# A change to a kernel

A Trainium2 kernel in raw Bass. Each change is traced through the code before it is run; then its result is given, and at the end why.

## The inputs

From the reference program:

~~~python
D_MODEL = 1024
BATCH = 1
SEQ = 256
DEPTH = 1
N_HEADS = 16
HEAD_DIM = 64
ATTN_W = N_HEADS * HEAD_DIM
Q_BLOCK = 128
LRU_W = D_MODEL
N_LRU_BLOCKS = 16
LRU_BLOCK = LRU_W // N_LRU_BLOCKS
CONV_W = 4
LRU_C = 8.0
N_BRANCHES = 2
IN_COLS = 3 * ATTN_W + N_HEADS + 2 * LRU_W + N_BRANCHES * D_MODEL
SPLITS = (ATTN_W, 2 * ATTN_W, 3 * ATTN_W, 3 * ATTN_W + N_HEADS,
          3 * ATTN_W + N_HEADS + LRU_W, 3 * ATTN_W + N_HEADS + 2 * LRU_W)
N_EXPERTS = 32
TOP_K = 4
D_EXPERT = D_MODEL
SWIGLU_ALPHA = 1.702
SWIGLU_LIMIT = 7.0
EXPERT_BLOCK = 256
RMS_EPS = 1e-6
kernel_name = "hybrid_fox_rglru_moe_block"
_drawn_inputs = setup_inputs
def setup_inputs(seed: int = 0) -> dict:
    key = jax.random.key(seed)
    ks = jax.random.split(key, 24)
    L, D, E, I = DEPTH, D_MODEL, N_EXPERTS, D_EXPERT
    nrm = lambda k, shape, s: jax.random.normal(k, shape, jnp.float32) * s
    u = jax.random.uniform(ks[9], (L, LRU_W), jnp.float32, 0.9, 0.999)
    p = u ** (1.0 / LRU_C)
    return {
        "x": nrm(ks[0], (BATCH, SEQ, D), 1.0),
        "norm1_scale": 1.0 + nrm(ks[1], (L, D), 0.02),
        "w_in": nrm(ks[2], (L, D, IN_COLS), D ** -0.5),
        "f_bias": 2.0 + nrm(ks[3], (L, N_HEADS), 0.5),
        "gate_bias": nrm(ks[4], (L, N_BRANCHES * D), 0.02),
        "conv_w": nrm(ks[5], (L, CONV_W, LRU_W), CONV_W ** -0.5),
        "conv_b": nrm(ks[6], (L, LRU_W), 0.02),
        "rg_wa": nrm(ks[7], (L, N_LRU_BLOCKS, LRU_BLOCK, LRU_BLOCK), LRU_BLOCK ** -0.5),
        "rg_ba": nrm(ks[8], (L, N_LRU_BLOCKS, LRU_BLOCK), 0.02),
        "rg_wx": nrm(ks[10], (L, N_LRU_BLOCKS, LRU_BLOCK, LRU_BLOCK), LRU_BLOCK ** -0.5),
        "rg_bx": nrm(ks[11], (L, N_LRU_BLOCKS, LRU_BLOCK), 0.02),
        "rg_lambda": jnp.log(p / (1.0 - p)),
        "w_attn_proj": nrm(ks[12], (L, ATTN_W, D), ATTN_W ** -0.5),
        "w_rec_proj": nrm(ks[13], (L, LRU_W, D), LRU_W ** -0.5),
        "w_out": nrm(ks[14], (L, D, D), D ** -0.5),
        "norm2_scale": 1.0 + nrm(ks[15], (L, D), 0.02),
        "router_w": nrm(ks[16], (L, D, E), D ** -0.5),
        "router_b": nrm(ks[17], (L, E), 0.01),
        "moe_w1": nrm(ks[18], (L, E, D, 2 * I), D ** -0.5),
        "moe_b1": nrm(ks[19], (L, E, 2 * I), 0.02),
        "moe_w2": nrm(ks[20], (L, E, I, D), I ** -0.5),
        "moe_b2": nrm(ks[21], (L, E, D), 0.02),
        "final_norm_scale": 1.0 + nrm(ks[22], (D,), 0.02),
    }
def setup_inputs(seed=0):
    import zlib
    import numpy as np
    out = dict(_drawn_inputs(seed))
    spreads = {}
    factors = {'gate_bias': 10.237,
     'rg_ba': 15.421,
     'rg_bx': 10.443,
     'moe_b1': 5.281,
     'moe_b2': 6.088,
     'final_norm_scale': 22.706}
    for name, (base, spread) in spreads.items():
        noise = np.random.default_rng([zlib.crc32(name.encode()), seed]).standard_normal(out[name].shape)
        drawn = base * np.exp(spread * noise) if base else spread * noise
        out[name] = __import__('jax').numpy.asarray(drawn.astype(out[name].dtype))
    for name, factor in factors.items():
        out[name] = (out[name] * factor).astype(out[name].dtype)
    return out
~~~

## The kernel

This version passes the check below. Parts that the changes do not touch are left out, as marked.

~~~python
import concourse.bass as bass
from concourse import mybir
from contextlib import ExitStack
fp32 = mybir.dt.float32
fp32r = mybir.dt.float32r
i32 = mybir.dt.int32
u32 = mybir.dt.uint32
ALU = mybir.AluOpType
ACT = mybir.ActivationFunctionType
AXX = mybir.AxisListType.X
P = 128
T = 256
TT = T // P
D = 1024
DC = D // P
HEADS = 16
DH = 64
PAIRS = HEADS // 2
CONV = 4
E = 32
TOPK = 4
EP = E // 2
CAP = 64
# ... lines 24 to 29 left out
NEG = -1.0e30
NOT_HERE = -1000.0
GELU_A = 0.044715
GELU_C = 0.7978845608028654
NB = 512
R = 6
SLOT = 4096
# ... lines 37 to 43 stand in the diff
Y0 = X0 + D
G0 = Y0 + D
CH_X, CH_Q, CH_K, CH_V, CH_Y, CH_G, CH_AP, CH_RP, CH_O = 0, 2, 4, 6, 8, 10, 14, 16, 18
MIX_CHUNKS = 20
# ... lines 48 to 54 stand in the diff
G0_PAIR, G1_PAIR = 5, 4
G0_ROUND, G1_ROUND = 1 + EP * G0_PAIR + 2, 1 + EP * G1_PAIR + 2
def build(nc, x, norm1_scale, w_in, f_bias, gate_bias, conv_w, conv_b, rg_wa, rg_ba, rg_wx, rg_bx,
          rg_lambda, w_attn_proj, w_rec_proj, w_out, norm2_scale, router_w, router_b,
          moe_w1, moe_b1, moe_w2, moe_b2, final_norm_scale, out):
    ctx = ExitStack()
    with ctx:
        def sb(name, shape, dt=fp32):
            return ctx.enter_context(nc.sbuf_tensor(name, shape, dt))
        def sem(name):
            return ctx.enter_context(nc.semaphore(name))
        def place(name, before_, shape):
            with ExitStack() as held:
                if before_:
                    held.enter_context(nc.sbuf_tensor(name + "_before", [P, before_], fp32))
                return held.enter_context(nc.sbuf_tensor(name, shape, fp32r))
# ... lines 71 to 73 left out
        ring = sb("ring", [P, R, SLOT])
        ROW = 2048
# ... lines 76 to 82 left out
        arena = sb("arena", [P, 12, ROW])
        def row(n):
            return arena[:, n, :]
# ... lines 86 to 89 left out
        xs = by_token(row(0))
# ... lines 91 to 110 left out
        xn2 = by_token(row(2))
        xn2T = by_chan(row(1))
        yS = row(1)[:, 0:1024]
# ... lines 114 to 123 left out
        selGT = r6[:, 512:768].rearrange("p (t s) -> p t s", t=TT)
# ... lines 125 to 129 left out
        posm = r6[:, 1472:1544].rearrange("p (t e) -> p t e", t=TT)
        top8 = r6[:, 1544:1560].rearrange("p (t k) -> p t k", t=TT)
        idx8 = r6[:, 1560:1576].rearrange("p (t k) -> p t k", t=TT).bitcast(u32)
# ... lines 133 to 174 stand in the diff
        full = [sem(f"full{i}") for i in range(4)]
        free = [sem(f"free{i}") for i in range(4)]
        pv_full, f_full, gates_full, scores_full = sem("pv_full"), sem("f_full"), sem("gates_full"), sem("scores_full")
        pt_full, o_full = sem("pt_full"), sem("o_full")
        logits_full, pos_full = sem("logits_full"), sem("pos_full")
        b1_used, hidden_full, y_full = sem("b1_used"), sem("hidden_full"), sem("y_full")
        g_full = [sem("g0_full"), sem("g1_full")]
        act_step = sem("act_step")
        xnH_ready, high, recH_ready, mergedH_ready = sem("xnH_ready"), sem("high"), sem("recH_ready"), sem("mergedH_ready")
# ... lines 184 to 190 stand in the diff
        ms_ready, xn_ready, pvT_ready, sp_ready = sem("ms_ready"), sem("xn_ready"), sem("pvT_ready"), sem("sp_ready")
        negc_ready, xc_ready, lru_m, h_ready = sem("negc_ready"), sem("xc_ready"), sem("lru_m"), sem("h_ready")
        scores_read, negmx_ready, probs_ready = sem("scores_read"), sem("negmx_ready"), sem("probs_ready")
        gelu_lin, rec_ready = sem("gelu_lin"), sem("rec_ready")
        mask_ready, rounds_ready = sem("mask_ready"), sem("rounds_ready")
        scatter_empty = sem("scatter_empty")
# ... lines 197 to 203 stand in the diff
        def wait_mix_chunk_used(eng, n):
            b, before_ = use(U_O + 2 + n - CH_O if n >= CH_O else U_X + 2 * n + 1)
            eng.wait_ge(full[b], before_ + 1)
        def wait_mix_half_used(eng, n, h):
            if CH_V <= n < CH_V + 2:
                wait_mix_chunk_used(eng, n)
            else:
                b, before_ = use(U_X + 2 * n + h)
                eng.wait_ge(full[b], before_ + 1)
        def chunk(n):
            return ring[:, n % RAW, :].rearrange("p (k n) -> p k n", k=DC)
        def w_high(n):
# ... lines 216 to 221 stand in the diff
        def split_low(eng, engine, u, done):
            eng.wait_ge(high, u + 1)
            n, c = u // 2, half_cols(u)
            engine.tensor_tensor(w_low(n)[:, :, c], chunk(n)[:, :, c], w_high(n)[:, :, c], ALU.subtract) \
                  .then_inc(done, 1)
        def further_rounds(eng, body):
            eng.wait_ge(rounds_ready, 1)
# ... lines 229 to 234 left out
        def _(sp_):
# ... lines 236 to 239 left out
            def rows(first, count, src):
# ... lines 241 to 255 left out
            for first, col, count in ((CH_X, X0, 2), (CH_Q, Q0, 2), (CH_K, K0, 2), (CH_V, V0, 2),
# ... lines 257 to 259 left out
                if first == CH_X:
                    sp_.wait_ge(wbd_zero, 1)
                    for g, w in enumerate((rg_wa, rg_wx)):
                        for b in range(2):
                            sp_.dma_start(wbd[b * 64:(b + 1) * 64, g, :, b * 64:(b + 1) * 64],
                                          w[0].rearrange("(c b) i j -> b i c j", b=2)[b]).then_inc(wbd_in, 16)
            for first, w in ((CH_AP, w_attn_proj), (CH_RP, w_rec_proj), (CH_O, w_out)):
# ... lines 267 to 281 stand in the diff
                if j < W1_CHUNKS - 1:
                    sp_.wait_ge(w1_used, g * (W1_CHUNKS - 1) + (j + 1))
                elif j == W1_CHUNKS - 1:
                    sp_.wait_ge(hidden_full, g * 4 + 4)
                elif j < PAIR_CHUNKS - 1:
# ... lines 287 to 324 stand in the diff
            def link(ins):
                step[0] += 1
                ins.then_inc(pool_step, 1)
                pool.wait_ge(pool_step, step[0])
            pl = nc.gpsimd
            link(pl.memset(ident[:], 0.0))
            pl.affine_select(out=ident[:], in_=ident[:], compare_op=ALU.not_equal, fill=1.0, base=0,
# ... lines 332 to 337 stand in the diff
            for j in (0, 2):
                pl.affine_select(out=causal[:, j, :], in_=causal[:, j, :], compare_op=ALU.is_ge,
                                 fill=NEG, base=0, pattern=[[-1, P]], channel_multiplier=1) \
                  .then_inc(consts_ready, 1)
            pl.iota(slot_no[:], pattern=[[1, CAP]], base=0, channel_multiplier=0,
                    allow_small_or_imprecise_dtypes=True).then_inc(consts_ready, 1)
            pl.iota(expert_no[:], pattern=[[1, E]], base=0, channel_multiplier=0,
                    allow_small_or_imprecise_dtypes=True).then_inc(consts_ready, 1)
# ... lines 346 to 356 stand in the diff
            def gelu_arg_out(n):
                c = slice(2 * n, 2 * n + 2)
                b, before_ = use(U_Y + n)
                pool.wait_ge(free[b], before_ + 1)
                pool.wait_ge(h_ready, DC)
                pl.tensor_tensor(gtmp[:, c, :], yT[:, c, :], yT[:, c, :], ALU.mult).then_inc(gelu_sq, 1)
                pool.wait_ge(gelu_lin, n + 1)
                pl.tensor_tensor(gtmp[:, c, :], gtmp[:, c, :], yT[:, c, :], ALU.mult).then_inc(gelu_arg, 1)
# ... lines 365 to 376 left out
            def gate_round(r):
                with pool.Fori(0, EP) as i:
                    g = pool.snap(i + r * EP)
                    for j in range(2):
                        c = slice(j * NB, (j + 1) * NB)
                        pool.wait_ge(sig_ready, g * 2 + (j + 1))
                        pool.wait_ge(act_ready, g * 2 + 1)
                        pl.tensor_tensor(gated[:, c], glu[:, c], sig[:, c], ALU.mult) \
# ... lines 385 to 390 stand in the diff
            def split(u):
                pe.wait_ge(low_odd if u % 2 else low_even, u // 2 + 1)
            def mm3(out_, stationary, moving, start, stop):
                mm(out_, stationary[0], moving[0], start=start, stop=False)
                mm(out_, stationary[0], moving[1], start=False, stop=False)
                return mm(out_, stationary[1], moving[0], start=False, stop=stop)
            xn_parts = (xnH, xnL)
            pe.wait_ge(ident_ready, 1)
# ... lines 399 to 458 left out
            for n in range(4):
                half, t = n // 2, n % 2
# ... lines 461 to 468 left out
            def scores(p):
                if p == 0:
                    pe.wait_ge(negc_ready, 1)
                    for n in range(4):
                        pe.wait_ge(free[use(U_K + n)[0]], use(U_K + n)[1] + 1)
                else:
# ... lines 475 to 481 stand in the diff
                        rows = slice(DH * a, DH * (a + 1))
                        last = mm(bank[4 + a][:, t * P:t * P + (t + 1) * P], qT[rows, p, t * P:(t + 1) * P],
                                  kT[rows, p, 0:(t + 1) * P], start=False, stop=(t == 0))
# ... lines 485 to 493 left out
            def values(p, a):
                h = 2 * p + a
                rows = slice(DH * a, DH * (a + 1))
# ... lines 497 to 546 left out
            for n in range(4):
                t, half = n // 2, n % 2
                b, before_ = use(U_O + n)
                if n == 3:
                    transposed2(0)
                for h in range(2):
                    split(2 * (CH_O + half) + h)
# ... lines 554 to 564 stand in the diff
            pe.wait_ge(mask_ready, 2)
            mm(bank[7][:, E:2 * E], before[:], mask[:, 1, :], start=False, stop=True)
            mm(bank[7][:, 2 * E:3 * E], ones[:], mask[:, 0, :], start=True, stop=False)
            mm(bank[7][:, 2 * E:3 * E], ones[:], mask[:, 1, :], start=False, stop=True).then_inc(pos_full, 1)
            def gather(number):
                pe.wait_ge(sel_ready, number)
                for j in range(2):
                    for c in range(4):
                        for t in range(TT):
                            last = mm(G[j][:, c * P:(c + 1) * P],
# ... lines 575 to 585 stand in the diff
                if not isinstance(r, int):
                    pe.wait_ge(g_free[0], u0)
                    pe.wait_ge(g_free[1], u1)
                gather(r * (EP + 1) + 1)
                with pe.Fori(0, EP) as i:
# ... lines 591 to 609 stand in the diff
                                s = slice(e * CAP, (e + 1) * CAP)
                                last = mm(H[b][s, :], xgT[:, k, s], w[:, e, b * NB:(b + 1) * NB],
                                          start=False, stop=(k == W1_CHUNKS - 1))
                            if k == W1_CHUNKS - 1:
                                last.then_inc(hidden_full, 1)
# ... lines 615 to 624 stand in the diff
                        last = tr(G[0][:, t * P:(t + 1) * P], selG[:, t, :], ident[:])
                    last.then_inc(g_full[0], 1)
                    for j in range(2):
                        pe.wait_ge(act_ready, g * 2 + (j + 2))
                        if j == 0:
                            pe.wait_ge(g_free[1], a1 + 3)
                        else:
                            pe.wait_ge(g_free[0], a0 + 4)
                        for c in range(4):
                            last = tr(G[1 - j][:, c * P:(c + 1) * P],
                                      actS[:, (4 * j + c) * P:(4 * j + c + 1) * P], ident[:])
                        last.then_inc(g_full[1 - j], 1)
# ... lines 637 to 648 stand in the diff
                        for kk in range(2):
                            k = 2 * m + kk
                            for half in range(2):
                                for e in range(2):
                                    s = slice(e * CAP, (e + 1) * CAP)
                                    last = mm(Y[half][s, :], actT[:, k, s], w[:, e, kk, half * NB:(half + 1) * NB],
                                              start=False, stop=(k == DC - 1))
                                if k == DC - 1:
# ... lines 657 to 674 stand in the diff
        def _(act):
            step = [0]
            fn = nc.scalar.activation
            def link(ins):
                step[0] += 1
                ins.then_inc(act_step, 1)
                act.wait_ge(act_step, step[0])
# ... lines 682 to 691 left out
            for n in (0, 2):
                b, before_ = use(U_XNT + n)
                act.wait_ge(full[b], before_ + 1)
                for c in range(2):
                    last = fn(xnT[:, 2 * n + c, :], bank[b][:, c * T:(c + 1) * T], ACT.Copy,
                              scale=pvT[:, PV_N1 + 2 * n + c:PV_N1 + 2 * n + c + 1])
# ... lines 698 to 725 left out
            def gates(c):
# ... lines 727 to 731 left out
                fn(ixT[:, c, :], z[:, T:2 * T], ACT.Tanh, bias=pvH[:, PV_BX + c:PV_BX + c + 1],
                   scale=0.5).then_inc(gates_read, 1)
                link(fn(uT[:, c, :], aT[:, c, :], ACT.Tanh, bias=sp[:, 1, c:c + 1], scale=sp[:, 1, c:c + 1]))
                fn(aT[:, c, :], aT[:, c, :], ACT.Exp, bias=sp[:, 2, c:c + 1],
                   scale=sp[:, 2, c:c + 1]).then_inc(lru_u, 1)
# ... lines 737 to 744 left out
            for n in range(4):
                half, t = n // 2, n % 2
# ... lines 747 to 762 left out
            for s in range(12):
# ... lines 764 to 766 left out
                if s < PAIRS:
                    for a in range(2):
                        act.wait_ge(negmx_ready, 2 * s + a + 1)
                        for t in range(2):
                            cols = slice(t * P, t * P + (t + 1) * P)
# ... lines 772 to 792 left out
                if 1 <= s <= 4:
                    n = s - 1
                    act.wait_ge(gelu_arg, n + 1)
                    fn(gtmp[:, 2 * n:2 * n + 2, :], gtmp[:, 2 * n:2 * n + 2, :], ACT.Tanh,
                       scale=GELU_C).then_inc(gelu_tanh, 1)
                if 0 <= p < PAIRS:
                    act.wait_ge(o_full, p + 1)
                    fn(attnH[:, p, :], bank[7][:, 0:T], ACT.Copy).then_inc(o_read, 1)
                if 1 <= s <= 4:
                    c = slice(2 * (s - 1), 2 * (s - 1) + 2)
                    act.wait_ge(rec_ready, s)
                    fn(recH[:, c, :], hT[:, c, :], ACT.Copy).then_inc(recH_ready, 1)
                split_high(2 * CH_Y + s + 4)
            for n in range(4):
                split_high(2 * CH_AP + n + 4)
            wait_mix_chunk_used(act, CH_AP + 1)
# ... lines 809 to 815 stand in the diff
                act.wait_ge(summed, n + 1)
                fn(mergedH[:, c, :], gA[:, c, :], ACT.Copy).then_inc(mergedH_ready, 1)
            def xn2T_out(t):
                b, before_ = use(U_XNT2 + 2 * t)
                act.wait_ge(full[b], before_ + 1)
                fn(xn2T[:, 0:4, t * P:(t + 1) * P], bank[b][:, :].rearrange("p (c t) -> p c t", c=4),
                   ACT.Copy).then_inc(free[b], 1)
            root(1, 0)
# ... lines 824 to 829 stand in the diff
                   accum_out=rout[:, 2 + t:3 + t]).then_inc(top_exp, 1)
            def gather_out(uses):
                for j in range(2):
                    act.wait_ge(g_full[j], uses[j] + 1)
                    fn(xgT[:, 4 * j:4 * j + 4, :], G[j][:, :].rearrange("p (c s) -> p c s", c=4),
                       ACT.Copy).then_inc(g_free[j], 1)
            def expert_round(r):
                u0, u1 = r * G0_ROUND, r * G1_ROUND
                gather_out((u0, u1))
                with act.Fori(0, EP) as i:
                    g = act.snap(i + r * EP)
                    a0 = u0 + 1 + i * G0_PAIR
                    a1 = u1 + 1 + i * G1_PAIR
# ... lines 843 to 850 left out
                    for j in range(2):
                        act.wait_ge(g_full[1 - j], (a1 + 4) if j == 0 else (a0 + 5))
                        fn(actT[:, 4 * j:4 * j + 4, :], G[1 - j][:, :].rearrange("p (c s) -> p c s", c=4),
                           ACT.Copy).then_inc(g_free[1 - j], 1)
                    act.wait_ge(y_full, g * 2 + 1)
                    fn(yS[:, 0:NB], Y[0][:, :], ACT.Copy).then_inc(y0_out, 1)
            expert_round(0)
            further_rounds(act, expert_round)
            for t in range(TT):
# ... lines 860 to 868 stand in the diff
            v = nc.vector
            def link(ins):
                step[0] += 1
                ins.then_inc(dve_step, 1)
                dve.wait_ge(dve_step, step[0])
            def half(n):
                return slice(n * NB, (n + 1) * NB)
            def square_sum(t, h):
                link(v.tensor_tensor_reduce(out=squares[:, t, half(h)], in0=xs[:, t, half(h)], in1=xs[:, t, half(h)],
                                            scale=1.0, scalar=0.0, op0=ALU.mult, op1=ALU.add,
# ... lines 879 to 882 left out
            def inv_rms(k, t):
                dve.wait_ge(std_ready, TT * k + t + 1)
                link(v.reciprocal(stat[:, 2 * TT + t:2 * TT + t + 1], stat[:, TT + t:TT + t + 1]))
                return stat[:, 2 * TT + t:2 * TT + t + 1]
# ... lines 887 to 909 left out
            for n in range(4):
                dve.wait_ge(xnH_ready, n + 1)
                c = slice(2 * n, 2 * n + 2)
                v.tensor_tensor(xnL[:, c, :], xnT[:, c, :], xnH[:, c, :], ALU.subtract).then_inc(xnL_ready, 1)
# ... lines 914 to 917 left out
            low(2)
            dve.wait_ge(f_l, 1)
            link(v.tensor_scalar(ftmp[:, T:2 * T], bank[4][0:HEADS, 0:T], fb[:, 0:1], 0.0, ALU.add, ALU.min))
# ... lines 921 to 927 stand in the diff
                                     ALU.mult, ALU.add))
                for j in range(1, CONV):
                    ins = v.scalar_tensor_tensor(xc[:, c, :], xp[:, c, j:j + T], w[j], xc[:, c, :], ALU.mult, ALU.add)
# ... lines 931 to 967 left out
            link(v.tensor_tensor(row(5), row(4), row(5), ALU.mult))
            for c in range(DC):
                v.tensor_tensor_scan(hT[:, c, :], aT[:, c, :], ixT[:, c, :], 0.0, ALU.mult, ALU.add).then_inc(h_ready, 1)
            low(2 * CH_V + 6)
# ... lines 972 to 978 stand in the diff
                        dve.wait_ge(pt_full, 2 * (p - 2) + a + 1)
                    for t in range(2):
                        cols = slice(t * P, t * P + (t + 1) * P)
                        m = 2 * a + t
                        last = v.tensor_tensor_reduce(
                            out=probs[:, q, a, cols], in0=bank[4 + a][:, cols],
# ... lines 985 to 990 left out
                for a in range(2):
                    dve.wait_ge(exp_ready, 4 * p + 2 * a + 2)
                    link(v.reciprocal(den[:, q, 2 * a:2 * a + 2], den[:, q, 2 * a:2 * a + 2]))
                    for t in range(2):
                        cols = slice(t * P, t * P + (t + 1) * P)
# ... lines 996 to 1041 left out
            def x1(t):
# ... lines 1043 to 1050 left out
                inv = inv_rms(1, t)
# ... lines 1052 to 1054 left out
            def xn2T_out(t):
                b, before_ = use(U_XNT2 + 2 * t + 1)
                dve.wait_ge(full[b], before_ + 1)
                v.tensor_copy(xn2T[:, 4:8, t * P:(t + 1) * P], bank[b][:, :].rearrange("p (c t) -> p c t", c=4)) \
                 .then_inc(free[b], 1)
            def choose(t):
# ... lines 1061 to 1063 left out
                link(v.max_index(out=idx8[:, t, :], in_max=top8[:, t, :], in_values=lg[:, t, :]))
                v.tensor_scalar(rout[:, t:t + 1], top8[:, t, 0:1], -1.0, None, ALU.mult).then_inc(top_neg, 1)
                link(v.tensor_copy(idxf[:, t, :], idx8[:, t, :]))
                link(v.tensor_tensor(oneh[:, t], expert_no[:, :].unsqueeze(1).to_broadcast([P, TOPK, E]),
# ... lines 1068 to 1074 stand in the diff
            xn2T_out(0)
            x1(1)
            choose(0)
# ... lines 1078 to 1082 left out
            v.tensor_scalar(posm[:, :, 0:E], posm[:, :, 0:E], NOT_HERE, None, ALU.add).then_inc(posm_ready, 1)
# ... lines 1084 to 1100 left out
            def expert_round(r):
                u0, u1 = r * G0_ROUND, r * G1_ROUND
                if not isinstance(r, int):
                    dve.wait_ge(g_free[0], u0)
                    dve.wait_ge(g_free[1], u1)
                    v.tensor_scalar(posm, posm, -float(CAP), None, ALU.add).then_inc(posm_ready, 1)
                dve.wait_ge(posm_ready, r + 1)
                v.tensor_tensor(sel4, numbers, of_pair(posm, 0), ALU.is_equal).then_inc(sel_ready, 1)
                if isinstance(r, int):
                    link(v.memset(yS, 0.0))
# ... lines 1111 to 1123 stand in the diff
                    a1 = u1 + 1 + i * G1_PAIR
                    i2 = i * 2
                    dve.wait_ge(g_full[0], a0)
                    dve.wait_ge(g_full[1], a1)
                    v.tensor_tensor(selG4, numbers, of_pair(posm, i2), ALU.is_equal).then_inc(slots_eq, 1)
                    dve.wait_ge(slots_eq, g + 1)
                    v.tensor_tensor(selG4, selG4, of_pair(gateE, i2), ALU.mult).then_inc(selG_ready, 1)
                    v.tensor_tensor(sel4, numbers, of_pair(posm, i2 + 2), ALU.is_equal).then_inc(sel_ready, 1)
                    for j in range(2):
# ... lines 1133 to 1136 left out
                        v.tensor_scalar(lin[:, c], H[2 + j][:, :], -LIMIT, LIMIT, ALU.max, ALU.min) \
                         .then_inc(lin_ready, 1)
                    for j in range(2):
                        c = slice(j * NB, (j + 1) * NB)
                        dve.wait_ge(gated_ready, g * 2 + (j + 2))
                        dve.wait_ge(lin_ready, g * 2 + (j + 2))
                        v.scalar_tensor_tensor(actS[:, c], lin[:, c], 1.0, gated[:, c], ALU.add, ALU.mult) \
                         .then_inc(act_ready, 1)
# ... lines 1145 to 1162 stand in the diff
def kernel(**inputs):
    import numpy as np
    import concourse.bacc as bacc
# ... lines 1166 to 1176 left out
~~~

## The check

Each version is built for the chip and then run in the instruction-level simulator with its race detector on. The run must end, and the outputs must be finite and agree with the reference within bounds. A version can fail by a data race, a semaphore race, a deadlock, NaN or inf, wrong values, a read of memory that it has not written, or a refusal by the build. The simulator fills memory that was never written with NaN and refuses most reads of bytes that still belong to an earlier tile.

## Change 1, to the kernel above

~~~diff
--- before.py
+++ after.py
@@ -37,7 +37,7 @@
 RAW = 3
 HI = 3
 LOW_X = 5
-SLOT_ORDER = (5, 2, 0, 3, 1, 4)
+SLOTS = 8
 Q0, K0, V0 = 0, D, 2 * D
 F0 = 3 * D
 X0 = F0 + HEADS
@@ -48,7 +48,7 @@
 W1_CHUNKS = DC
 W2_CHUNKS = DC // 2
 PAIR_CHUNKS = W1_CHUNKS + W2_CHUNKS
-assert PAIR_CHUNKS == 2 * R
+SLOT_OF = [(5, 7, 2, 6, 0, 3, 1, 4)[j % SLOTS] for j in range(PAIR_CHUNKS)]
 U_XNT, U_X, U_Q, U_K, U_V, U_Y, U_G, U_AP, U_RP, U_O, U_XNT2 = 0, 4, 8, 12, 16, 20, 24, 32, 36, 40, 44
 MIX_USES = 48
 PV_N1, PV_CW, PV_CB, PV_BA, PV_BX, PV_LAM, PV_GB, PV_ROWS = 0, 8, 40, 48, 56, 64, 72, 88
@@ -133,42 +133,44 @@
         idxf = r6[:, 1576:1592].rearrange("p (t k) -> p t k", t=TT)
         gk = r6[:, 1592:1600].rearrange("p (t k) -> p t k", t=TT)
         rout = r6[:, 1600:1632]
-        b1s = row(9)[0:2, :]
-        b2s = row(10)[0:2, 0:D]
-        rw = row(10)[:, D:D + DC * E].rearrange("p (k e) -> p k e", k=DC)
-        rb = row(10)[:, D + DC * E:D + DC * E + E]
         n2b = row(11)[:, 0:D]
-        fnb = row(11)[:, D:2 * D]
+        fnb = row(11)[:, 0:D]
+        b1s = row(11)[0:8, D:D + NB]
+        b2s = row(11)[32:36, D:D + NB]
+        rw = row(11)[:, D + NB:D + NB + DC * E].rearrange("p (k e) -> p k e", k=DC)
+        rb = row(11)[:, D + NB + DC * E:D + NB + DC * E + E]
         ident = sb("ident", [P, P])
         causal = sb("causal", [P, 3, P])
         before = sb("before", [P, P])
         ones = sb("ones", [P, P])
         slot_no = sb("slot_no", [P, CAP])
         expert_no = sb("expert_no", [P, E])
-        halves = sb("halves", [2, P])
         pvT = sb("pvT", [P, PV_ROWS])
         pvH = sb("pvH", [P, PV_ROWS])
         sp = sb("sp", [P, 3, DC])
         fb = sb("fb", [HEADS, 1])
-        negc = sb("negc", [HEADS, T + P])
+        negc_parts = ctx.enter_context(nc.sbuf_tensor("negc_parts", [DH, T + P], fp32r))
+        head_rows = ctx.enter_context(nc.sbuf_tensor("head_rows", [DH, HEADS], fp32r))
         stat = sb("stat", [P, 3 * TT])
         sumsq = sb("sumsq", [P, TT, 2])
         eps = sb("eps", [P, 1])
         probs = sb("probs", [P, 2, 2, 3 * P])
         ftmp = probs[0:HEADS, :, :, :].rearrange("p a b c -> p (a b c)")
+        negc = ftmp[:, 2 * T:2 * T + T + P]
         mx = sb("mx", [P, 2, 4])
         den = sb("den", [P, 2, 4])
         pT = sb("pT", [P, 2, 3 * P])
         rounds_i = sb("rounds_i", [P, 1], i32)
         bank = [ctx.enter_context(nc.psum_tensor(f"bank{i}", [P, NB], fp32)) for i in range(8)]
         H, G, Y = bank[0:4], bank[4:6], bank[6:8]
-        slot_full = [sem(f"slot_full{i}") for i in range(R)]
+        slot_full = [sem(f"slot_full{i}") for i in range(SLOTS)]
         x_in, wf_in, pv_in, fb_in = [sem("x0_in"), sem("x1_in")], sem("wf_in"), sem("pv_in"), sem("fb_in")
-        wbd_in, rw_in, rb_in, norms_in = sem("wbd_in"), sem("rw_in"), sem("rb_in"), sem("norms_in")
+        wbd_in, rw_in, rb_in, norms_in, final_in = sem("wbd_in"), sem("rw_in"), sem("rb_in"), sem("norms_in"), sem("final_in")
         b1_full, b2_full, out_done = sem("b1_full"), sem("b2_full"), sem("out_done")
         ident_ready, consts_ready, pool_step = sem("ident_ready"), sem("consts_ready"), sem("pool_step")
         low_odd = sem("low_odd")
-        recL_ready = sem("recL_ready")
+        recL_ready, scaled = sem("recL_ready"), sem("scaled")
+        rows_zero = sem("rows_zero")
         wbd_zero, xp_zero, eps_ready = sem("wbd_zero"), sem("xp_zero"), sem("eps_ready")
         gelu_sq, gelu_arg, gated_ready = sem("gelu_sq"), sem("gelu_arg"), sem("gated_ready")
         w1_used, w2_used = sem("w1_used"), sem("w2_used")
@@ -184,7 +186,7 @@
         std_ready, lam_l, f_l = sem("std_ready"), sem("lam_l"), sem("f_l")
         gates_read, lru_u, lru_i, lru_root = sem("gates_read"), sem("lru_u"), sem("lru_i"), sem("lru_root")
         exp_ready, pt_read, o_read, gelu_tanh = sem("exp_ready"), sem("pt_read"), sem("o_read"), sem("gelu_tanh")
-        top_exp, sig_ready, y0_out = sem("top_exp"), sem("sig_ready"), sem("y0_out")
+        top_exp, sig_ready, y0_out, fin_ready = sem("top_exp"), sem("sig_ready"), sem("y0_out"), sem("fin_ready")
         dve_step = sem("dve_step")
         xnL_ready, low_even = sem("xnL_ready"), sem("low_even")
         attn_ready, summed, merged_ready = sem("attn_ready"), sem("summed"), sem("merged_ready")
@@ -197,7 +199,7 @@
         top_neg = sem("top_neg")
         sel_ready, selG_ready, posm_ready = sem("sel_ready"), sem("selG_ready"), sem("posm_ready")
         glu_ready, lin_ready, slots_eq, act_ready = sem("glu_ready"), sem("lin_ready"), sem("slots_eq"), sem("act_ready")
-        y1_out, fin_ready = sem("y1_out"), sem("fin_ready")
+        y1_out, inv_ready, summed_up = sem("y1_out"), sem("inv_ready"), sem("summed_up")
         g_free = [sem("g0_free"), sem("g1_free")]
         def use(n):
             return n % 4, n // 4
@@ -216,6 +218,12 @@
             return high_w[:, n % 2, :].rearrange("p (k n) -> p k n", k=DC)
         def w_low(n):
             return low_w[:, n % RAW, :].rearrange("p (k n) -> p k n", k=DC)
+        def expert_slot(j):
+            n = SLOT_OF[j]
+            return ring[:, n, :] if n < R else \
+                arena[:, 2 * n - 5:2 * n - 3, :].rearrange("p a b -> p (a b)")
+        def load_biases(eng, table, dst, first, done):
+            eng.dma_start(dst, table[0, first, :].rearrange("e (b n) -> (e b) n", n=NB)).then_inc(done, 16)
         def half_cols(u):
             return slice(u % 2 * 2 * P, (u % 2 + 1) * 2 * P)
         HALF_CHUNKS = 2 * MIX_CHUNKS
@@ -267,15 +275,15 @@
                 for j in range(2):
                     mix_chunk(first + j, w[0][:, j * NB:(j + 1) * NB])
             def load(j, i):
-                s = SLOT_ORDER[j % R]
+                s, dst = SLOT_OF[j], expert_slot(j)
                 if j < W1_CHUNKS:
-                    sp_.dma_start(ring[:, s, :].rearrange("p (e n) -> p e n", e=2),
+                    sp_.dma_start(dst.rearrange("p (e n) -> p e n", e=2),
                                   moe_w1[0, bass.ds(i * 2, 2), j * P:(j + 1) * P, :]
                                   .rearrange("e p n -> p e n")).then_inc(slot_full[s], 16)
                     return
                 k = 2 * (j - W1_CHUNKS)
                 for e in range(2):
-                    sp_.dma_start(ring[:, s, e * 2048:(e + 1) * 2048].rearrange("p (k n) -> p k n", k=2),
+                    sp_.dma_start(dst[:, e * 2048:(e + 1) * 2048].rearrange("p (k n) -> p k n", k=2),
                                   moe_w2[0, bass.ds(i * 2 + e, 1), k * P:(k + 2) * P, :]
                                   .rearrange("e (k p) n -> p (e k) n", p=P)).then_inc(slot_full[s], 16)
             def wait_used(g, j):
@@ -287,38 +295,50 @@
                     sp_.wait_ge(w2_used, g * (W2_CHUNKS - 1) + (j - W1_CHUNKS + 1))
                 else:
                     sp_.wait_ge(y_full, g * 2 + 2)
+            def wait_slot(g, j):
+                wait_used(g, j + SLOTS if j + SLOTS < PAIR_CHUNKS else j)
             def load_round(r):
                 if isinstance(r, int):
-                    for j in range(R):
-                        wait_mix_chunk_used(sp_, (CH_G + 3, 17, 18, 18, 19, 19)[j])
+                    for j in range(SLOTS):
+                        if j == 3:
+                            sp_.wait_ge(merged_ready, 4)
+                        else:
+                            wait_mix_chunk_used(sp_, (CH_G + 3, CH_AP + 1, 17, None, 18, 18, 19, 19)[j])
                         if j == 1:
-                            sp_.dma_start(b1s, moe_b1[0, 0:2, :]).then_inc(b1_full, 16)
-                            sp_.dma_start(b2s, moe_b2[0, 0:2, :]).then_inc(b2_full, 16)
+                            load_biases(sp_, moe_b1, b1s, slice(0, 2), b1_full)
+                            load_biases(sp_, moe_b2, b2s, slice(0, 2), b2_full)
                         load(j, 0)
                 else:
-                    sp_.wait_ge(b1_used, r * EP)
-                    sp_.dma_start(b1s, moe_b1[0, 0:2, :]).then_inc(b1_full, 16)
                     wait_used(r * EP - 1, PAIR_CHUNKS - 1)
-                    sp_.dma_start(b2s, moe_b2[0, 0:2, :]).then_inc(b2_full, 16)
-                    for j in range(R):
+                    load_biases(sp_, moe_b2, b2s, slice(0, 2), b2_full)
+                    for j in range(SLOTS):
+                        wait_slot(r * EP - 1, j)
                         load(j, 0)
                 with sp_.Fori(0, EP - 1) as i:
                     g = sp_.snap(i + r * EP)
-                    for j in range(R, PAIR_CHUNKS):
-                        wait_used(g, j - R)
+                    for j in range(SLOTS, PAIR_CHUNKS):
+                        wait_used(g, j - SLOTS)
                         load(j, i)
-                    sp_.wait_ge(b1_used, g + 1)
-                    sp_.dma_start(b1s, moe_b1[0, bass.ds(i * 2 + 2, 2), :]).then_inc(b1_full, 16)
-                    for j in range(R):
-                        wait_used(g, PAIR_CHUNKS - R + j)
+                        if j == SLOTS:
+                            sp_.wait_ge(b1_used, g + 1)
+                            load_biases(sp_, moe_b1, b1s, bass.ds(i * 2 + 2, 2), b1_full)
+                    for j in range(SLOTS):
+                        wait_slot(g, j)
                         load(j, i + 1)
-                        if j == R - 1 - W2_CHUNKS + 2:
-                            sp_.dma_start(b2s, moe_b2[0, bass.ds(i * 2 + 2, 2), :]).then_inc(b2_full, 16)
-                for j in range(R, PAIR_CHUNKS):
-                    wait_used(r * EP + (EP - 1), j - R)
+                        if j == 0:
+                            load_biases(sp_, moe_b2, b2s, bass.ds(i * 2 + 2, 2), b2_full)
+                for j in range(SLOTS, PAIR_CHUNKS):
+                    wait_used(r * EP + (EP - 1), j - SLOTS)
                     load(j, EP - 1)
+                sp_.wait_ge(b1_used, r * EP + EP)
+                load_biases(sp_, moe_b1, b1s, slice(0, 2), b1_full)
             load_round(0)
             further_rounds(sp_, load_round)
+            for n in range(2 * TT):
+                t, cols = n // 2, slice((n % 2) * NB, (n % 2 + 1) * NB)
+                sp_.wait_ge(fin_ready, n + 1)
+                sp_.dma_start(out[0, t * P:(t + 1) * P, cols], xn2[:, t, cols]).then_inc(out_done, 16)
+            sp_.wait_ge(out_done, 16 * 2 * TT)
         @block.gpsimd
         def _(pool):
             step = [0]
@@ -332,6 +352,8 @@
                              pattern=[[-1, P]], channel_multiplier=1).then_inc(ident_ready, 1)
             pl.memset(eps[:], EPS).then_inc(eps_ready, 1)
             pl.memset(row(6), 0.0).then_inc(wbd_zero, 1)
+            pl.memset(negc_parts[:], 0.0).then_inc(rows_zero, 1)
+            pl.memset(head_rows[:], 0.0).then_inc(rows_zero, 1)
             pl.memset(xp[:, :, 0:CONV - 1], 0.0).then_inc(xp_zero, 1)
             pl.memset(ones[:], 1.0).then_inc(consts_ready, 1)
             link(pl.memset(causal[:], 0.0))
@@ -346,11 +368,6 @@
             link(pl.memset(before[:], 1.0))
             pl.affine_select(out=before[:], in_=before[:], compare_op=ALU.is_gt, fill=0.0, base=0,
                              pattern=[[1, P]], channel_multiplier=-1).then_inc(consts_ready, 1)
-            link(pl.memset(halves[:], 1.0))
-            link(pl.affine_select(out=halves[:], in_=halves[:], compare_op=ALU.is_ge, fill=0.0, base=0,
-                                  pattern=[[1, P]], channel_multiplier=-CAP))
-            pl.affine_select(out=halves[:], in_=halves[:], compare_op=ALU.is_gt, fill=0.0, base=CAP,
-                             pattern=[[-1, P]], channel_multiplier=CAP).then_inc(consts_ready, 1)
             def low(u):
                 if u % 2 and u < HALF_CHUNKS:
                     split_low(pool, pl, u, low_odd)
@@ -385,6 +402,11 @@
                           .then_inc(gated_ready, 1)
             gate_round(0)
             further_rounds(pool, gate_round)
+            pool.wait_ge(final_in, 16)
+            pool.wait_ge(summed_up, 1)
+            for n in range(2 * TT):
+                t, cols = n // 2, slice((n % 2) * NB, (n % 2 + 1) * NB)
+                pl.tensor_tensor(xn2[:, t, cols], xs[:, t, cols], fnb[:, cols], ALU.mult).then_inc(scaled, 1)
         @block.tensor
         def _(pe):
             mm, tr = nc.tensor.matmul, nc.tensor.transpose
@@ -475,7 +497,7 @@
                     pe.wait_ge(scores_read, 2 * p)
                 for a in range(2):
                     h = 2 * p + a
-                    mm(bank[4 + a][:, 0:3 * P], ident[0:HEADS, h:h + 1].to_broadcast([HEADS, P]), negc[:, :],
+                    mm(bank[4 + a][:, 0:3 * P], head_rows[:, h:h + 1].to_broadcast([DH, P]), negc_parts[:, :],
                        start=True, stop=False)
                 for t in (1, 0):
                     for a in range(2):
@@ -554,11 +576,24 @@
                 pe.wait_ge(free[b], before_)
                 last = token_rows(bank[b], (mergedH, mergedL), t, CH_O + half, merged_ready)
                 last.then_inc(full[b], 1)
+            def row_on_slots(out_, rows, n):
+                p0 = 32 if rows is b2s else 0
+                k = 4 if rows is b2s else 8
+                return mm(out_, ident[p0:p0 + k, p0 + n:p0 + n + 1].to_broadcast([k, CAP]), rows[:, :],
+                          start=True, stop=False)
+            def first_biases(banks):
+                for b in banks:
+                    for e in range(2):
+                        last = row_on_slots(H[b][e * CAP:(e + 1) * CAP, :], b1s, e * 4 + b)
+                return last
             pe.wait_ge(rw_in, 16)
             logits(0)
+            pe.wait_ge(b1_full, 16)
+            first_biases((0, 1))
             transposed2(1)
             logits(1)
-            pe.wait_ge(consts_ready, 7)
+            first_biases((2, 3)).then_inc(b1_used, 1)
+            pe.wait_ge(consts_ready, 6)
             pe.wait_ge(mask_ready, 1)
             mm(bank[7][:, 0:E], before[:], mask[:, 0, :], start=True, stop=True)
             mm(bank[7][:, E:2 * E], ones[:], mask[:, 0, :], start=True, stop=False)
@@ -575,11 +610,14 @@
                                       xn2[:, t, (4 * j + c) * P:(4 * j + c + 1) * P], sel[:, t, :],
                                       start=(t == 0), stop=(t == TT - 1))
                     last.then_inc(g_full[j], 1)
-            def scatter(uses):
+            def scatter(uses, y_out, last=False):
                 for n in range(4):
                     t, half = n // 2, n % 2
-                    pe.wait_ge(g_free[half], uses[half] + t)
-                    mm(G[half][:, :], selGT[:, t, :], yS[:, half * NB:(half + 1) * NB],
+                    if t == 0:
+                        pe.wait_ge((y0_out, y1_out)[half], y_out)
+                    if t == 0 or not last:
+                        pe.wait_ge(g_free[half], uses[half] + t)
+                    mm((Y if last and t else G)[half][:, :], selGT[:, t, :], yS[:, half * NB:(half + 1) * NB],
                        start=True, stop=True).then_inc(g_full[half], 1)
             def expert_round(r):
                 u0, u1 = r * G0_ROUND, r * G1_ROUND
@@ -591,19 +629,11 @@
                     g = pe.snap(i + r * EP)
                     a0 = u0 + 1 + i * G0_PAIR
                     a1 = u1 + 1 + i * G1_PAIR
-                    pe.wait_ge(glu_ready, g * 2 + 1)
-                    pe.wait_ge(lin_ready, g * 2 + 1)
-                    pe.wait_ge(b1_full, g * 16 + 16)
-                    for b in range(4):
-                        for e in range(2):
-                            s = slice(e * CAP, (e + 1) * CAP)
-                            last = mm(H[b][s, :], halves[:, s], b1s[:, b * NB:(b + 1) * NB], start=True, stop=False)
-                    last.then_inc(b1_used, 1)
                     pe.wait_ge(g_free[0], a0)
                     pe.wait_ge(g_free[1], a1)
                     for k in range(W1_CHUNKS):
-                        s_ = SLOT_ORDER[k % R]
-                        w = ring[:, s_, :].rearrange("p (e n) -> p e n", e=2)
+                        s_ = SLOT_OF[k]
+                        w = expert_slot(k).rearrange("p (e n) -> p e n", e=2)
                         pe.wait_ge(slot_full[s_], slot_fill(g, k))
                         for b in range(4):
                             for e in range(2):
@@ -615,10 +645,8 @@
                         if k < W1_CHUNKS - 1:
                             last.then_inc(w1_used, 1)
                     gather(r * (EP + 1) + (i + 2))
-                    pe.wait_ge(y0_out, g + 1)
-                    pe.wait_ge(y1_out, g + 1)
                     pe.wait_ge(scatter_empty, r + 1)
-                    scatter((a0 + 1, a1 + 1))
+                    scatter((a0 + 1, a1 + 1), g + 1)
                     pe.wait_ge(selG_ready, g + 1)
                     pe.wait_ge(g_free[0], a0 + 3)
                     for t in range(TT):
@@ -637,12 +665,11 @@
                     pe.wait_ge(b2_full, g * 16 + 16)
                     for half in range(2):
                         for e in range(2):
-                            s = slice(e * CAP, (e + 1) * CAP)
-                            mm(Y[half][s, :], halves[:, s], b2s[:, half * NB:(half + 1) * NB], start=True, stop=False)
+                            row_on_slots(Y[half][e * CAP:(e + 1) * CAP, :], b2s, e * 2 + half)
                     pe.wait_ge(g_free[1], a1 + 4)
                     for m in range(W2_CHUNKS):
-                        s_ = SLOT_ORDER[(W1_CHUNKS + m) % R]
-                        w = ring[:, s_, :].rearrange("p (e k n) -> p e k n", e=2, k=2)
+                        s_ = SLOT_OF[W1_CHUNKS + m]
+                        w = expert_slot(W1_CHUNKS + m).rearrange("p (e k n) -> p e k n", e=2, k=2)
                         pe.wait_ge(slot_full[s_], slot_fill(g, W1_CHUNKS + m))
                         if m == 2:
                             pe.wait_ge(g_free[0], a0 + 5)
@@ -657,18 +684,18 @@
                                     last.then_inc(y_full, 1)
                         if m < W2_CHUNKS - 1:
                             last.then_inc(w2_used, 1)
+                    pe.wait_ge(glu_ready, g * 2 + 3)
+                    pe.wait_ge(lin_ready, g * 2 + 3)
+                    pe.wait_ge(b1_full, g * 16 + 32)
+                    first_biases(range(4)).then_inc(b1_used, 1)
                 done = (r + 1) * EP
-                pe.wait_ge(y0_out, done + 1)
-                pe.wait_ge(y1_out, done + 1)
-                scatter((u0 + 1 + EP * G0_PAIR, u1 + 1 + EP * G1_PAIR))
+                scatter((u0 + 1 + EP * G0_PAIR, u1 + 1 + EP * G1_PAIR), done + 1, last=True)
             def slot_fill(g, j):
-                s = SLOT_ORDER[j % R]
+                s = SLOT_OF[j]
                 mix = len([n for n in range(MIX_CHUNKS) if n % RAW == s])
-                per = [16 if m < W1_CHUNKS else 32 for m in range(PAIR_CHUNKS) if SLOT_ORDER[m % R] == s]
-                upto = sum((16 if m < W1_CHUNKS else 32) for m in range(j + 1) if SLOT_ORDER[m % R] == s)
+                per = [16 if m < W1_CHUNKS else 32 for m in range(PAIR_CHUNKS) if SLOT_OF[m] == s]
+                upto = sum((16 if m < W1_CHUNKS else 32) for m in range(j + 1) if SLOT_OF[m] == s)
                 return g * sum(per) + (16 * mix + upto)
-            for n in range(4):
-                pe.wait_ge(free[n], MIX_USES // 4)
             expert_round(0)
             further_rounds(pe, expert_round)
         @block.scalar
@@ -809,7 +836,6 @@
             act.dma_start(rw, router_w[0].rearrange("(k p) e -> p k e", p=P)).then_inc(rw_in, 16)
             act.dma_start(rb[:], router_b[0].partition_broadcast(P)).then_inc(rb_in, 16)
             act.dma_start(n2b, norm2_scale[0].partition_broadcast(P)).then_inc(norms_in, 16)
-            act.dma_start(fnb, final_norm_scale.partition_broadcast(P)).then_inc(norms_in, 16)
             for n in range(4):
                 c = slice(2 * n, 2 * n + 2)
                 split_high(2 * CH_RP + n + 4)
@@ -824,6 +850,8 @@
             xn2T_out(0)
             root(1, 1)
             xn2T_out(1)
+            act.wait_ge(xn_ready, TT + 4)
+            act.dma_start(fnb, final_norm_scale.partition_broadcast(P)).then_inc(final_in, 16)
             for t in range(TT):
                 act.wait_ge(top_neg, t + 1)
                 fn(gk[:, t, :], top8[:, t, 0:TOPK], ACT.Exp, bias=rout[:, t:t + 1],
@@ -860,9 +888,10 @@
                 root(2, t)
             for n in range(2 * TT):
                 t, cols = n // 2, slice((n % 2) * NB, (n % 2 + 1) * NB)
-                act.wait_ge(fin_ready, n + 1)
-                act.dma_start(out[0, t * P:(t + 1) * P, cols], xn2[:, t, cols]).then_inc(out_done, 16)
-            act.wait_ge(out_done, 16 * 2 * TT)
+                act.wait_ge(scaled, n + 1)
+                act.wait_ge(inv_ready, t + 1)
+                fn(xn2[:, t, cols], xn2[:, t, cols], ACT.Copy, scale=stat[:, 2 * TT + t:2 * TT + t + 1]) \
+                    .then_inc(fin_ready, 1)
         @block.vector
         def _(dve):
             step = [0]
@@ -921,7 +950,14 @@
             link(v.tensor_tensor(ftmp[:, 0:T], ftmp[:, 0:T], ftmp[:, T:2 * T], ALU.subtract))
             link(v.memset(ftmp[:, T:2 * T], 1.0))
             link(v.tensor_tensor_scan(negc[:, P:P + T], ftmp[:, T:2 * T], ftmp[:, 0:T], 0.0, ALU.mult, ALU.add))
-            v.tensor_copy(negc[:, 0:P], negc[:, P:2 * P]).then_inc(negc_ready, 1)
+            link(v.tensor_copy(negc[:, 0:P], negc[:, P:2 * P]))
+            dve.wait_ge(rows_zero, 2)
+            dve.wait_ge(ident_ready, 1)
+            link(v.tensor_copy(negc_parts[0:HEADS, :], negc))
+            link(v.tensor_tensor(negc, negc, negc_parts[0:HEADS, :], ALU.subtract))
+            link(v.tensor_copy(negc_parts[32:32 + HEADS, :], negc))
+            link(v.tensor_copy(head_rows[0:HEADS, :], ident[0:HEADS, 0:HEADS]))
+            v.tensor_copy(head_rows[32:32 + HEADS, :], ident[32:32 + HEADS, 32:32 + HEADS]).then_inc(negc_ready, 1)
             def conv(c):
                 w = [pvT[:, PV_CW + j * DC + c:PV_CW + j * DC + c + 1] for j in range(CONV)]
                 link(v.tensor_scalar(xc[:, c, :], xp[:, c, 0:T], w[0], pvT[:, PV_CB + c:PV_CB + c + 1],
@@ -972,7 +1008,7 @@
             def softmax(p):
                 q = p % 2
                 if p == 0:
-                    dve.wait_ge(consts_ready, 7)
+                    dve.wait_ge(consts_ready, 6)
                 for a in range(2):
                     dve.wait_ge(scores_full, 2 * p + a + 1)
                     if p >= 2:
@@ -1068,7 +1104,7 @@
                                      idxf[:, t, 0:TOPK].unsqueeze(2).to_broadcast([P, TOPK, E]), ALU.is_equal))
                 v.tensor_reduce(mask[:, t, :], oneh[:, t].rearrange("p k e -> p e k"), AXX, ALU.add) \
                  .then_inc(mask_ready, 1)
-            dve.wait_ge(norms_in, 32)
+            dve.wait_ge(norms_in, 16)
             dve.wait_ge(rb_in, 16)
             link(v.memset(posm, NOT_HERE))
             x1(0)
@@ -1111,13 +1147,16 @@
                 v.memset(selGT, 0.0).then_inc(scatter_empty, 1)
                 if isinstance(r, int):
                     gates_and_rounds()
-                def add_back(uses):
+                def add_back(uses, last=False):
                     for n in range(4):
                         t, half = n // 2, n % 2
                         cols = slice(half * NB, (half + 1) * NB)
                         dve.wait_ge(g_full[half], uses[half] + (t + 1))
-                        v.tensor_tensor(xs[:, t, cols], G[half][:, :], xs[:, t, cols], ALU.add) \
-                         .then_inc(g_free[half], 1)
+                        v.tensor_tensor(xs[:, t, cols], (Y if last and t else G)[half][:, :], xs[:, t, cols],
+                                        ALU.add).then_inc(g_free[half], 1)
+                    if last:
+                        for half in range(2):
+                            dve.wait_ge(g_free[half], uses[half] + 2)
                 with dve.Fori(0, EP) as i:
                     g = dve.snap(i + r * EP)
                     a0 = u0 + 1 + i * G0_PAIR
@@ -1145,18 +1184,17 @@
                     add_back((a0 + 1, a1 + 1))
                     dve.wait_ge(y_full, g * 2 + 2)
                     v.tensor_copy(yS[:, NB:2 * NB], Y[1][:, :]).then_inc(y1_out, 1)
-                add_back((u0 + 1 + EP * G0_PAIR, u1 + 1 + EP * G1_PAIR))
+                add_back((u0 + 1 + EP * G0_PAIR, u1 + 1 + EP * G1_PAIR), last=True)
             expert_round(0)
             further_rounds(dve, expert_round)
+            v.memset(mx[:, 0, 0:1], 0.0).then_inc(summed_up, 1)
             for t in range(TT):
                 for h in range(2):
                     square_sum(t, h)
                 mean_square(t)
             for t in range(TT):
-                inv = inv_rms(2, t)
-                for h in range(2):
-                    v.scalar_tensor_tensor(xn2[:, t, half(h)], xs[:, t, half(h)], inv, fnb[:, half(h)],
-                                           ALU.mult, ALU.mult).then_inc(fin_ready, 1)
+                dve.wait_ge(std_ready, TT * 2 + t + 1)
+                v.reciprocal(stat[:, 2 * TT + t:2 * TT + t + 1], stat[:, TT + t:TT + t + 1]).then_inc(inv_ready, 1)
 _INS = ["x", "norm1_scale", "w_in", "f_bias", "gate_bias", "conv_w", "conv_b", "rg_wa", "rg_ba", "rg_wx",
         "rg_bx", "rg_lambda", "w_attn_proj", "w_rec_proj", "w_out", "norm2_scale", "router_w", "router_b",
         "moe_w1", "moe_b1", "moe_w2", "moe_b2", "final_norm_scale"]
~~~

### Trace

1. Hunks in order.
 - `SLOT_ORDER` becomes `SLOT_OF`: eight slots, twelve chunks.
 - Row 11 takes `b1s`, `b2s`, `rw`, `rb`; `fnb` shares columns 0:D with `n2b`. `halves` goes, `negc` moves into `ftmp`, and `negc_parts` and `head_rows` (fp32r) come.
 - `slot_full` grows to 8. New semaphores: `final_in`, `scaled`, `rows_zero`, `inv_ready`, `summed_up`.
 - SP: `expert_slot`, `load_biases`, `wait_slot`, new load order, output DMAs.
 - Pool: two memsets, no `halves`, final multiply by `fnb`.
 - PE: fp32r decay row, `row_on_slots`, early biases, `scatter(..., last)` into `Y`, no `free` loop.
 - ACT: later `fnb` load, final scaling.
 - DVE: parts of `negc`, wait counts, `add_back(last)`, `summed_up`, `inv_ready`.

2. Slots. `SLOT_OF` is 5,7,2,6,0,3,1,4,5,7,2,6. Slot 6 is `arena[:, 7:9]` and slot 7 is `arena[:, 9:11]`, each 2*2048 = 4096 floats, equal to `SLOT`. Row 11 lies outside both. Its columns are 0:1024, 1024:1536 for the biases, 1536:1792 for `rw` and 1792:1824 for `rb`, inside 2048.

3. Can a load overwrite a chunk in use? j = 8..11 waits for `wait_used(g, j - SLOTS)`, chunks 0..3, the same slots. For the next pair, j = 0..3 waits for chunks 8..11 and j = 4..7 for chunks 4..7. The waits are `w1_used >= 7g+j+1`, `hidden_full >= 4g+4`, `w2_used >= 3g+j-7` and `y_full >= 2g+2`, matching PE's increments. Waiting for chunk 8 before loading the next chunk 0 makes no cycle, since chunks 8..11 of this pair were issued earlier on SP.

4. Fill counts. Slot 5 gets 16 for chunk 0 and 32 for chunk 8, so 48 per pair. `slot_fill(0,0)` = 16, `slot_fill(0,8)` = 48, `slot_fill(15,8)` = 768. Slots 0..2 add their mix fills and the others add none. Both W2 DMAs are covered by the full 32, and the earlier fill of that slot was waited for by PE before its use, so a mixed count cannot pass a wait early.

5. First loads. Slot 5 waits for CH_G+3, slot 2 for chunk 17 (17 % 3 = 2), slot 0 for 18, slot 1 for 19, and slots 3 and 4, the high parts, for 18 and 19. Slot 6 waits for `merged_ready >= 4` and slot 7 for CH_AP+1. What rows 7 to 9 hold then is in lines left out. Rows 10 and 11 were already loaded after CH_AP+1 by ACT. `squares` also has its row in lines left out; whether it meets rows 7..10 or `xn2` cannot be read. The printed lines show no conflict.

6. Bias layout. `(e b) n` with n = 512 gives 2*4 = 8 rows for `moe_b1` and 2*2 = 4 for `moe_b2`. The indices `e * 4 + b` and `e * 2 + half` match. For `b2s` both operands start at partition 32, and `ident[32:36, 32+n]` is one at row n. Contraction 4 from partition 32 is an allowed row position, and output starts 0 and 64 are allowed too. The two experts' start flags clear different quadrants.

7. Bias counts. `b1_full` is 16 first; pair g's reload makes 16(g+2), which is the PE wait `g * 16 + 32`. SP waits for `b1_used >= g+1`: 1 after the early biases, g+1 after pair g-1. For g = 15 the load after the loop waits for 16, which pair 14 supplies, and makes 272 = 15*16+32. Round 1 begins with experts 0 and 1 already in `H`, and its first reload makes 288, as needed. The `b2s` reload follows `w2_used` for chunk 8. PE issued the bias matmuls before it, and the Trainium skill's TensorE page states that matmuls complete in program order.

8. Are the `H` banks free? Uses 44 and 45 are banks 0 and 1, 46 and 47 banks 2 and 3. `first_biases((0, 1))` follows `logits(0)`, and `(2, 3)` follows `logits(1)`. Those logits need `xn2T`, whose writers increment `free[b]`; the waits themselves are in lines left out. In the loop, `glu_ready` and `lin_ready` reach 2g+3 after both halves (`lin_ready` is waited for at `g * 2 + (j + 2)`), so the new waits protect pair g's reads. DVE makes those increments before `act_ready`, so no cycle appears.

9. Constants. Increments are ones 1, causal 2, slots 1, experts 1, `before` 1: six. Both waits say 6, so this closes.

10. Decay rows. `negc` is `ftmp` columns 512:896 of 1536, beyond the 2T used by the scan. DVE writes the high part at 0..15 and the remainder at 32..47, every step linked. `head_rows` copies identity blocks to the same rows; the memsets supply the zeros, guarded by `rows_zero >= 2`. The 64-row product therefore gives high plus remainder. Storage falls: 512+1536 bytes out, 1536+64 in. The two-input subtract starts both inputs in quadrant 0.

11. Row tiles: does the 64-row bias product into bank 5 meet the product from partitions 64..127 into bank 5? The Trainium skill's PSUM page says that concurrent writes from different row tiles of one mode collide. Between them stands the a = 0 score from rows 0..63, the same tile as the bias, so the bias has finished streaming before that one streams. The drain tail is not excluded by any stated rule. This stays a modest risk.

12. `fnb`. ACT waits for `xn_ready >= TT + 4` before overwriting `n2b`. This fits two first-norm increments and four from `x1`, but the increments are in lines left out. `norms_in` now has one DMA before the wait of 16.

13. Last scatter. `uses` for G0 is 0+1+80 = 81. t = 0 waits for `g_free` 81. t = 1 writes `Y[half]`, whose readers finished by `y0_out`/`y1_out >= done + 1`. DVE takes `G`, then `Y`, at `g_full` 82 and 83, then waits for `g_free` 83 = `G0_ROUND`. For G1 it is 1+64 = 65, then 67 = `G1_ROUND`. A further round waits for these before it reaches `Y`. In the loop, each half of `yS` is still waited for by its own semaphore at t = 0.

14. Ending. The DVE memset that increments `summed_up` comes after the waits for all last adds, so Pool reads finished `xs`. PE's last gather read of `xn2` precedes the last scatter, hence Pool's write too. ACT waits for `scaled >= n+1` and `inv_ready >= t+1`, then SP waits for `fin_ready`. The result x·scale·inv is the old product in another order, and `out_done` waits for 64. ACT Copy with a per-partition scale is already used for `xnT`. Closed.

15. Weighing. No count or index in the printed lines fails. The riskiest new access is slot 7 and slot 6 over arena rows 7..10 while the mix phase ends; it is held by CH_AP+1 and `merged_ready >= 4`, with the aliases unseen. After it come the row `squares` occupies and the row-tile question, either of which would appear as a race. A pass is the more likely forecast.

Verdict before the run: it passes the check (chance of passing: 72 in 100).

### Result

The version was refused by the build.

~~~text
AssertionError: memset: ap has dtype dt.float32r, which MEMSET cannot write (the compiler back end fails NEFF generation with NCC_IXCG864, an ISA check); memset a float32 bitcast of the access pattern instead, ap.bitcast(dt.float32), which fills it with the constant's float32 bits (a float32r matmul truncates the low 12 mantissa bits of whatever the tile holds)
  line 1212, in kernel: build(nc, *args)
  line 342, in build: @block.gpsimd
  line 355, in _: pl.memset(negc_parts[:], 0.0).then_inc(rows_zero, 1)
~~~

## Trying a fix

The build refused `pl.memset(negc_parts[:], 0.0).then_inc(rows_zero, 1)`, named at line 355, because its access pattern has dtype `dt.float32r`, which MEMSET cannot write. Change 1 allocates `negc_parts` with `fp32r` and adds that memset. The next line repeats the slip: `head_rows` is also `fp32r`, and `pl.memset(head_rows[:], 0.0)` would be refused next. The zeros are needed. The product runs over all 64 rows, while DVE fills only rows 0 to 15 and 32 to 47 of each tensor. A repair has to write zero bits into the same bytes and keep both increments, since DVE waits for `rows_zero` to reach 2. Viewing only the memset outputs as `fp32` does this. Changing the allocations instead would take away the `fp32r` operands and the split into high part and remainder.

~~~diff
--- before.py
+++ after.py
@@ -353,6 +353,6 @@
             pl.memset(eps[:], EPS).then_inc(eps_ready, 1)
             pl.memset(row(6), 0.0).then_inc(wbd_zero, 1)
-            pl.memset(negc_parts[:], 0.0).then_inc(rows_zero, 1)
-            pl.memset(head_rows[:], 0.0).then_inc(rows_zero, 1)
+            pl.memset(negc_parts[:].bitcast(fp32), 0.0).then_inc(rows_zero, 1)
+            pl.memset(head_rows[:].bitcast(fp32), 0.0).then_inc(rows_zero, 1)
             pl.memset(xp[:, :, 0:CONV - 1], 0.0).then_inc(xp_zero, 1)
             pl.memset(ones[:], 1.0).then_inc(consts_ready, 1)
~~~

Both memsets now have a float32 output over the same bytes. Zero has the same bits in either view, and truncating low mantissa bits leaves it zero. The size, the order and `rows_zero` stay as they were. The build had already passed the allocations and the SP block. What the refusal may have hidden is the rest: the copies into `fp32r`, the bias products from partition 32, the row tiles of bank 5 and the arena aliases. A pass is somewhat more likely. Chance of passing: 71 in 100.

The patched version failed with a data race.

~~~text
PsumBankConflict: PSUM bank conflict (core 0): PE WRITE(bank5) and the earlier PE WRITE(bank5) both use PSUM bank 5, partitions 0-31, and nothing orders them: the earlier instruction is PE instruction #715 and engine PE is only synchronized with PE instructions through #641. PSUM collision: two Tensor Engine matmuls from different row tiles (stationary operands at SBUF partitions 0 and 64, tiling mode 64x128) write the same PSUM bank quadrant (partitions 0-127 and 0-127) without ordering. The PE array runs different row tiles of one tiling mode concurrently; on trn2 this is NRT error 1004 (PSUM_COLLISION) at 4 or more fp32 columns per matmul and silently wrong sums at 1-2 columns. Order the two with a semaphore wait, or put them on different banks. (neuron-cc's scheduler fences such pairs, in a pass concourse does not run; Tile serializes the accesses to each PSUM bank.)
[cut]
~~~

### A second try, on top of the first

The first fault is gone: the kernel now builds, and the run shows a row-tile collision it hid, the one that step 11 left open. The message names two writes to bank 5, with stationary operands at partitions 0 and 64, in tiling mode 64x128. Change 1 made the decay product 64 rows deep from partition 0, while the `a` = 1 score uses `qT` rows 64 to 127. Only the `a` = 0 score stands between them, in bank 4, and no wait. Before change 1 the decay product had 16 rows, so it ran in another tiling mode. A repair can order the two or leave that mode. Making `negc_parts` and `head_rows` 128 rows deep gives a product that fills all rows; the memsets supply zeros in the added rows. A semaphore wait would also do, but needs a new count.

~~~diff
--- before.py
+++ after.py
@@ -150,6 +150,6 @@
         sp = sb("sp", [P, 3, DC])
         fb = sb("fb", [HEADS, 1])
-        negc_parts = ctx.enter_context(nc.sbuf_tensor("negc_parts", [DH, T + P], fp32r))
-        head_rows = ctx.enter_context(nc.sbuf_tensor("head_rows", [DH, HEADS], fp32r))
+        negc_parts = ctx.enter_context(nc.sbuf_tensor("negc_parts", [P, T + P], fp32r))
+        head_rows = ctx.enter_context(nc.sbuf_tensor("head_rows", [P, HEADS], fp32r))
         stat = sb("stat", [P, 3 * TT])
         sumsq = sb("sumsq", [P, TT, 2])
@@ -498,5 +498,5 @@
                 for a in range(2):
                     h = 2 * p + a
-                    mm(bank[4 + a][:, 0:3 * P], head_rows[:, h:h + 1].to_broadcast([DH, P]), negc_parts[:, :],
+                    mm(bank[4 + a][:, 0:3 * P], head_rows[:, h:h + 1].to_broadcast([P, P]), negc_parts[:, :],
                        start=True, stop=False)
                 for t in (1, 0):
~~~

The decay product now spans both 64-row halves, so it is no longer one of two row tiles of one mode. The passing kernel already put products of two different modes into this bank. The added rows contribute zero, and the memsets cover them before DVE's copies. Bytes per partition and all counts stay the same. The next risks are later and untouched: the arena aliases, `squares` and the early bias banks, so a pass is likely but not sure. Chance of passing: 74 in 100.

The patched version passed the check.

The run confirms that float32 views get the fills past the build, and that the 128-row product removes the reported collision in the check; the patched version was not run on a chip. Each fault is cured, and no wait was added. Both fills are mended together, so neither was tested alone. Given up is the 64-row depth of the decay product; the split into high part and remainder stays.

## Why change 1 failed

Two rules decide the case. The builder's message gives the first: a memset needs a destination dtype that its instruction can write. Before the change no printed memset filled a tensor declared `fp32r`, so the question did not arise.

The second is the rule of the Trainium skill's PSUM page that step 11 cites: software has to keep two row tiles of one tiling mode from writing one bank at the same time. Before the change the decay product had `HEADS` = 16 rows and the scores 64, so the two were not of one mode. With only the float32 views in place the 64-row form was reported as a race; with 128 rows the check passed.

On a chip. The build refuses this version, so no program exists and nothing reaches a chip.

The trace in hindsight. Step 10 went wrong. It wrote "the memsets supply the zeros, guarded by `rows_zero >= 2`" and checked the order of the fills, never whether MEMSET may write their dtype. The declarations end in `fp32r`, and the fills name the tensors without a bitcast. Both are printed, which should have prompted the question of operand legality for each new Pool instruction. The exact rule comes from the message.

Step 11 found the right pair of products and then weighed it too lightly. An intervening score from the same rows as the decay product is no semaphore wait, and it writes bank 4. The first try's run reported that pair as a collision, so it was a fault and not "a modest risk". The patched version takes the decay product out of the 64-row mode.

Step 10's storage count does stand: 512 + 1536 bytes out, 1536 + 64 in. Step 15 ranked the row-tile question last and forecast a pass, with that question open and an operand rule unchecked.

To carry over. When a change adds a tensor declared float32r, check the dtype of every instruction that writes it, fills included: by the message here, MEMSET needs a float32 bitcast of the access pattern. When a change alters the number of rows of a matmul, check which different row tiles of its new mode write the same quadrant of one PSUM bank. A semaphore wait or an explicit drain between its writes, different banks or, as here, a product that leaves that mode cures such a pair.
